# A change to a kernel

A Trainium2 kernel in Tile for eight cores. Each change is traced through the code before it is run; then its result is given, and at the end why.

## The inputs

From the reference program:

~~~python
D_MODEL = 1024
BATCH = 1
SEQ = 2048
DEPTH = 1
HEAD_DIM = 64
A_HEADS = 6
A_WIDTH = A_HEADS * HEAD_DIM
GMLP_CHUNK = 128
POOL_WINDOWS = (2, 4, 8, 16)
B_GROUPS = len(POOL_WINDOWS)
B_GROUP_DIM = 64
B_WIDTH = B_GROUPS * B_GROUP_DIM
DILATED_CONFIGS = ((128, 1), (512, 4), (2048, 16))
C_HEADS_PER_GROUP = 2
C_GROUPS = len(DILATED_CONFIGS)
C_HEADS = C_GROUPS * C_HEADS_PER_GROUP
C_WIDTH = C_HEADS * HEAD_DIM
C_OUT_WIDTH = C_HEADS_PER_GROUP * HEAD_DIM
MIX_WIDTH = A_WIDTH + B_WIDTH + C_WIDTH
IN_WIDTH = 2 * A_WIDTH + B_WIDTH + 3 * C_WIDTH
OUT_WIDTH = A_WIDTH + B_WIDTH + C_OUT_WIDTH
N_BUCKETS = 32
MAX_DISTANCE = 1024
MEM_LEN = 256
X_HEADS = 4
X_HEAD_DIM = D_MODEL // X_HEADS
D_FF = 128 * ((8 * D_MODEL // 3 + 127) // 128)
CONV_WIDTH = 3
EPS = 1e-6
NEG_INF = -1e30
kernel_name = "hybrid_gmlp_pool_dilated_encoder"
~~~

The reference program's inputs, by name, type and shape, before any split over the cores:

~~~text
x: bfloat16 [1, 2048, 1024]
mem: bfloat16 [1, 256, 1024]
rel_table: bfloat16 [32, 6]
mem_norm_g: bfloat16 [1024]
norm_mix_g: bfloat16 [1, 1024]
w_in: bfloat16 [1, 1024, 2176]
b_in: bfloat16 [1, 2176]
gmlp_v_g: bfloat16 [1, 6, 64]
gmlp_w_s: bfloat16 [1, 6, 128, 128]
gmlp_b_s: bfloat16 [1, 6, 128]
pool_w: bfloat16 [1, 4, 64, 64]
pool_b: bfloat16 [1, 4, 64]
pool_scale: bfloat16 [1, 256]
w_out: bfloat16 [1, 768, 1024]
b_out: bfloat16 [1, 1024]
norm_mem_g: bfloat16 [1, 1024]
xattn_w_q: bfloat16 [1, 1024, 1024]
xattn_w_kv: bfloat16 [1, 1024, 2048]
xattn_w_o: bfloat16 [1, 1024, 1024]
xattn_b_o: bfloat16 [1, 1024]
norm_ffn_g: bfloat16 [1, 1024]
ffn_w_up: bfloat16 [1, 1024, 5632]
ffn_b_up: bfloat16 [1, 5632]
ffn_conv_w: bfloat16 [1, 3, 5632]
ffn_conv_b: bfloat16 [1, 5632]
ffn_w_down: bfloat16 [1, 2816, 1024]
ffn_b_down: bfloat16 [1, 1024]
final_norm_g: bfloat16 [1024]
~~~

## The kernel

This version passes the check below.

~~~python
import contextlib
import functools
import math
import numpy as np
import ml_dtypes
from concourse import mybir
import concourse.bass as bass
from concourse.libnrt import TRN2_NUM_CORES_PER_NODE, PhysicalAddress, get_dma_mask_from_physical, logical_to_physical_core_id
BF = mybir.dt.bfloat16
F32 = mybir.dt.float32
HF = mybir.dt.float16
ACT = mybir.ActivationFunctionType
ALU = mybir.AluOpType
AX = mybir.AxisListType
GROUPS = [list(range(8))]
EPS = 1e-6
NEG = -1e30
FT = 22
SYNC = mybir.DependencyInfo(mybir.DependencyClass.Sync, mybir.DependencyReason.DATA)
def input_shard_spec():
    return {"x": (None, ("core_a", "core_b", "hbm"), None)}
def _bucket(rel):
    nb = 16
    ret = (rel > 0).astype(np.int32) * nb
    n = np.abs(rel)
    large = 8 + (np.log(np.maximum(n, 1) / 8) / math.log(1024 / 8) * 8).astype(np.int32)
    large = np.minimum(large, nb - 1)
    return ret + np.where(n < 8, n, large)
TW = (640, 320, 144)
T0 = (0, 640, 960)
def _onehot(g, c=0):
    first = (-320, -128, -15 - 16 * c)[g]
    delta = np.arange(TW[g]) + first
    ok = np.abs(delta) <= 64
    b = _bucket(delta * (1, 4, 16)[g])
    idx = np.arange(TW[g])
    out = np.zeros((33, TW[g]), np.float32)
    out[b[ok], idx[ok]] = 1.0
    out[32, idx[~ok]] = NEG
    return out
@functools.cache
def _route(node, phys):
    at = [logical_to_physical_core_id(lg, node, trn_type="TRN2") for lg in range(TRN2_NUM_CORES_PER_NODE)]
    lg = at.index(phys)
    first = lg - lg % 8
    root = at[first]
    masks = [get_dma_mask_from_physical(p, root) for p in at[first:first + 8]]
    return lg % 8, root, masks[lg % 8], sum(bin(m).count("1") for m in masks)
def _percore():
    out = np.zeros((8, 128, 40), np.float32)
    wins = (2, 4, 8, 16)
    pos = np.arange(2048)
    for c in range(8):
        for t in range(2):
            for half in range(2):
                w = wins[2 * t + half]
                cnt = np.clip(pos + w // 2, 0, 2048) - np.clip(pos - w // 2, 0, 2048)
                corr = 1.0 / cnt
                rows = slice(64 * half, 64 * half + 64)
                out[c, rows, 8 * t:8 * t + 8] = corr[256 * c:256 * c + 8]
                out[c, rows, 16 + 8 * t:24 + 8 * t] = corr[256 * c + 248:256 * c + 256]
        out[c, :, 32] = NEG if c == 0 else 0.0
        out[c, :, 33] = NEG if c == 7 else 0.0
        out[c, :, 34] = 0.0 if c == 0 else 1.0
        out[c, :, 35] = 0.0 if c == 7 else 1.0
        out[c, :, 36] = -1.0 if c == 0 else 0.0
        out[c, :, 37] = -1.0 if c == 7 else 0.0
        for half in range(2):
            out[c, 64 * half:64 * half + 64, 38] = 1.0 / wins[half]
            out[c, 64 * half:64 * half + 64, 39] = 1.0 / wins[2 + half]
    return out
def kernel(tc, ins, outs):
    nc = tc.nc
    V, S, P, T = nc.vector, nc.scalar, nc.gpsimd, nc.tensor
    pid = nc.partition_id()
    ident_d = nc.inline_tensor(np.eye(128).astype(ml_dtypes.bfloat16), name="ident_c")
    oh_s = np.concatenate([_onehot(0), _onehot(1)], 1).astype(ml_dtypes.bfloat16)
    oh_c = np.stack([_onehot(2, c) for c in range(8)]).astype(ml_dtypes.bfloat16)
    onehot_d = nc.inline_tensor(oh_s, name="onehot_c")
    onehot2_d = nc.inline_tensor(oh_c, name="onehot2_c")
    percore_d = nc.inline_tensor(_percore(), name="percore_c")
    def after(inst, *deps):
        for d in deps:
            tc.add_manual_dep(inst.ins, d.ins.name, SYNC, reason="order")
        return inst
    es = contextlib.ExitStack()
    with es:
        one = es.enter_context(tc.tile_pool(name="one", bufs=1))
        ring = es.enter_context(tc.tile_pool(name="ring", bufs=8))
        ntmp = es.enter_context(tc.tile_pool(name="ntmp", bufs=2))
        dram = es.enter_context(tc.tile_pool(name="dram", bufs=1, space=bass.MemoryType.DRAM))
        ps = es.enter_context(tc.psum_pool(name="ps", bufs=4))
        ps2s = contextlib.ExitStack()
        ps2 = ps2s.enter_context(tc.psum_pool(name="ps2", bufs=2))
        def bank(dt=F32):
            return ps.tile([128, 512 if dt == F32 else 1024], dt, name="bank", tag="bank")
        def bank2():
            return ps2.tile([128, 2, 512], F32, name="bank2", tag="bank2")
        mixes = contextlib.ExitStack()
        mix = mixes.enter_context(tc.tile_pool(name="mix", bufs=1))
        tmp = mixes.enter_context(tc.tile_pool(name="tmp", bufs=2))
        ENG = mybir.EngineType
        order = contextlib.ExitStack()
        order.enter_context(tc.manual_schedule(engines={ENG.PE, ENG.Activation, ENG.DVE, ENG.Pool, ENG.SP}))
        def vrow(name):
            return ins[name][:].flatten().rearrange("(r c) -> r c", c=128)
        warm = mix.tile([128, 512], BF, name="warm")
        V.memset(warm[:], 1.0)
        tabx = mix.tile([33, 6], BF, name="tabx")
        V.memset(tabx[:], 1.0)
        ident = one.tile([128, 128], BF, name="ident")
        S.dma_start(out=ident[:], in_=ident_d[:, :])
        x = ins["x"][0]
        xb = mix.tile([128, 2, 1024], BF, name="xb")
        for t in range(2):
            nc.sync.dma_start(out=xb[:, t, :], in_=x[128 * t:128 * t + 128, :])
        rowsA = mix.tile([25, 128], BF, name="rowsA")
        S.dma_start(out=rowsA[0:8, :], in_=vrow("norm_mix_g"))
        S.dma_start(out=rowsA[8:25, :], in_=vrow("b_in"))
        w_in = ins["w_in"][0].rearrange("(k p) c -> p k c", p=128)
        def load_win(c0, n, dep=()):
            w = ring.tile([128, 8, 512], BF, name="wr", tag="wr")
            after(nc.sync.dma_start(out=w[:, :, 0:n], in_=w_in[:, :, c0:c0 + n]), *dep)
            return w
        w_k = load_win(1408, 384)
        w_v = load_win(1792, 384)
        w_q = load_win(1024, 384)
        w_z = load_win(768, 256)
        oh = mix.tile([33, 1104], BF, name="oh")
        S.dma_start(out=oh[:, 0:960], in_=onehot_d[:, :])
        P.dma_start(out=tabx[0:32, :], in_=ins["rel_table"][:, :])
        P.dma_start(out=oh[:, 960:1104], in_=onehot2_d[bass.ds(pid, 1), :, :].rearrange("o p c -> (o p) c"))
        pc = one.tile([128, 40], F32, name="pc")
        P.dma_start(out=pc[:], in_=percore_d[bass.ds(pid, 1), :, :].rearrange("o p c -> (o p) c"))
        offs = {}
        rowsC = mix.tile([31, 128], BF, name="rowsC")
        r = 0
        cdma = []
        for nm, n in (("gmlp_v_g", 3), ("pool_b", 2), ("pool_scale", 2), ("mem_norm_g", 8), ("norm_mem_g", 8), ("norm_ffn_g", 8)):
            offs[nm] = (r, r + n)
            cdma.append((rowsC[r:r + n, :], vrow(nm)))
            r += n
        for o, i in cdma[:4]:
            P.dma_start(out=o, in_=i)
        kvb0 = mix.tile([128, 10, 2, 2, 64], HF, name="kvb0")
        kvb1 = mix.tile([128, 2, 11, 256], HF, name="kvb1")
        kvb2 = mix.tile([128, 2, 8, 256], HF, name="kvb2")
        zxa = mix.tile([128, 10, 2, 2, 8], HF, name="zxa")
        hxa = one.tile([128, 10, 16], HF, name="hxa")
        mall = one.tile([128, 8, 512], HF, name="mall")
        mhalf = one.tile([128, 12], F32, name="mhalf")
        V.memset(mhalf[:], -0.5)
        V.memset(kvb0[:, 0:10:9], 0.0)
        V.memset(zxa[:, 0:10:9], 0.0)
        V.memset(hxa[:, 0:10:9, :], 0.0)
        V.memset(kvb1[:, :, 0, :], 0.0)
        V.memset(kvb1[:, :, 9:11, :], 0.0)
        idh = one.tile([128, 128], HF, name="idh")
        V.tensor_copy(out=idh[:], in_=ident[:])
        cces = contextlib.ExitStack()
        cc = cces.enter_context(tc.collective(replica_groups=GROUPS, shared_outs=[kvb0[:], kvb1[:], kvb2[:], zxa[:], mall[:], hxa[:]], sems=6))
        qblk = [mix.tile([128, 4, 2, 64], HF, name=f"qblk{g}") for g in range(2)]
        qblk.append(mix.tile([128, 4, 4, 2, 16, 4], HF, name="qblk2"))
        for qb in qblk:
            V.memset(qb[:], 0.0)
        def norm_sq(ss, xt, half, n=512):
            junk = ntmp.tile([128, 1024], BF, name="junk", tag="junk", bufs=1)
            S.activation(junk[:, 0:n], xt, ACT.Square, scale=1.0 / 32, accum_out=ss[:, half:half + 1])
        def new_ss():
            return ntmp.tile([128, 2], F32, name="ss", tag="ss", bufs=4)
        def norm_rs(ss, halves=2):
            rs = ntmp.tile([128, 1], F32, name="rs", tag="rs", bufs=4)
            if halves == 2:
                V.scalar_tensor_tensor(rs[:], ss[:, 0:1], EPS, ss[:, 1:2], ALU.add, ALU.add)
            else:
                V.tensor_scalar(rs[:], ss[:, 0:1], EPS, None, ALU.add)
            P.tensor_tensor(rs[:], rs[:], mhalf[:, 0:1], ALU.pow)
            return rs
        def norm_hn(xt, rs):
            h = ntmp.tile([128, 1024], HF, name="hn", tag="hn")
            for kk in range(2):
                V.tensor_scalar(h[:, 512 * kk:512 * kk + 512], xt[:, 512 * kk:512 * kk + 512], rs[:], None, ALU.mult)
            return h
        def norm_tr(h):
            pt = bank(HF)
            ptv = pt[:].rearrange("p (k c) -> p k c", k=8)
            for k in range(8):
                T.transpose(ptv[:, k, :], h[:, 128 * k:128 * k + 128], idh[:])
            return ptv
        def norm_g(ptv, dst, g):
            for kk in range(2):
                sl = slice(4 * kk, 4 * kk + 4)
                V.tensor_tensor(dst[:, sl, :], ptv[:, sl, :], g[:, sl].unsqueeze(2).broadcast_to([128, 4, 128]), ALU.mult)
        pw = bank()
        for _ in range(9):
            T.matmul(pw[:], warm[:, 0:128], warm[:], start=True, stop=True)
        VA = one.tile([128, 25], F32, name="VA")
        pt = bank(BF)
        T.transpose(pt[:, 0:25], rowsA[:], ident[0:25, 0:25])
        V.tensor_copy(out=VA[:], in_=pt[:, 0:25])
        bin_ = VA[:, 8:25]
        hT = mix.tile([128, 8, 256], HF, name="hT")
        sss = [new_ss(), new_ss()]
        rss, hs, pts = [], [], []
        for t in range(2):
            norm_sq(sss[t], xb[:, t, :], 0, 1024)
        for t in range(2):
            rss.append(norm_rs(sss[t], 1))
        for t in range(2):
            hs.append(norm_hn(xb[:, t, :], rss[t]))
        tz = mix.tile([2, 1104], BF, name="tz")
        def dummy(n):
            for _ in range(n):
                T.matmul(pw[:, 0:128], warm[:, 0:128], warm[:, 0:128], start=True, stop=True)
        def tz_rows():
            pb2 = bank2()
            T.matmul(pb2[0:2, 0, :], tabx[:, 0:2], oh[:, 0:512], start=True, stop=True)
            T.matmul(pb2[0:2, 1, 0:128], tabx[:, 0:2], oh[:, 512:640], start=True, stop=True)
            S.copy(tz[:, 0:640], pb2[0:2].rearrange("p a b -> p (a b)")[:, 0:640])
            pb = bank()
            T.matmul(pb[0:2, 0:320], tabx[:, 2:4], oh[:, 640:960], start=True, stop=True)
            S.copy(tz[:, 640:960], pb[0:2, 0:320])
        def tz_core():
            pb = bank()
            T.matmul(pb[0:2, 0:144], tabx[:, 4:6], oh[:, 960:1104], start=True, stop=True)
            S.copy(tz[:, 960:1104], pb[0:2, 0:144])
        tz_rows()
        dummy(6)
        pts.append(norm_tr(hs[0]))
        dummy(4)
        pts.append(norm_tr(hs[1]))
        dummy(10)
        norm_g(pts[0], hT[:, :, 0:128], VA[:, 0:8])
        V.tensor_tensor(hT[:, 0:4, 128:256], pts[1][:, 0:4, :], VA[:, 0:4].unsqueeze(2).broadcast_to([128, 4, 128]), ALU.mult)
        for k in range(4, 8):
            S.activation(hT[:, k, 128:256], pts[1][:, k, :], ACT.Copy, scale=VA[:, k:k + 1])
        def bcast(name, n, c0=0, dep=None):
            t = (one if n == 1024 else mix).tile([128, n], BF, name="bc_" + name)
            after(P.dma_start(out=t[:], in_=bass.AP(tensor=ins[name][:].tensor, offset=c0, ap=[[0, 128], [1, n]])), *([dep] if dep else []))
            return t
        for o, i in cdma[4:]:
            P.dma_start(out=o, in_=i)
        bv = bcast("b_in", 384, 384)
        win0 = mix.tile([128, 2, 6, 64], HF, name="win0")
        kve = mix.tile([128, 2, 2, 64], HF, name="kve")
        kvl = {g: mix.tile([128, 2, 256], HF, name=f"kvl{g}") for g in (1, 2)}
        zt = [mix.tile([128, 272], F32, name=f"z{t}") for t in range(2)]
        ze = mix.tile([128, 2, 2, 8], HF, name="ze")
        def proj(w, c0, n=256):
            pb = bank()
            for k in range(8):
                T.matmul(pb[:, 0:n], w[:, k, c0:c0 + 128], hT[:, k, 0:n], start=k == 0, stop=k == 7)
            return pb
        trig = {}
        for g in (2, 1, 0):
            for v, w in ((0, w_k), (1, w_v)):
                pb = proj(w, 128 * g)
                ci = (1408 if v == 0 else 1792) // 128 + g
                dst = win0[:, v, 1:5, :].rearrange("p a b -> p (a b)") if g == 0 else kvl[g][:, v, :]
                kv_done = S.activation(dst, pb[:, 0:256], ACT.Identity, bias=bin_[:, ci:ci + 1])
                if g == 0:
                    V.tensor_copy(out=kve[:, v], in_=win0[:, v, 1:5:3, :])
                if g == 2 and v == 0:
                    tz_core()
            if g == 2:
                inc = cc.remote_dma_broadcast_einops(kvb2[:], kvl[2][:], remote_sem=cc.sems[0], repeat="R p v f -> S p v R f")
            elif g == 1:
                inc = cc.remote_dma_broadcast_einops(kvb1[:, :, 1:9, :], kvl[1][:], remote_sem=cc.sems[1], repeat="R p v f -> S p v R f")
            else:
                inc = cc.remote_dma_broadcast_einops(kvb0[:, 1:9].rearrange("p r v s c -> p r (v s c)"), kve[:].rearrange("p v s c -> p (v s c)"), remote_sem=cc.sems[2], repeat="R p f -> S p R f")
            trig[g] = kv_trig = cc.last_trigger
        tzd = dram.tile([2, 1104], BF, name="tzd")
        nc.sync.dma_start(out=tzd[:], in_=tz[:])
        bias0 = mix.tile([128, 4, 384], BF, name="bias0")
        bias1 = mix.tile([128, 384], BF, name="bias1")
        tt = tzd[:].tensor
        to = tzd[:].offset
        for h in range(2):
            rows = slice(64 * h, 64 * h + 64)
            base = to + h * 1104
            nc.sync.dma_start(out=bias0[rows, :, :], in_=bass.AP(tensor=tt, offset=base + 4, ap=[[4, 64], [-1, 4], [1, 384]]))
            nc.sync.dma_start(out=bias1[rows, 0:256], in_=bass.AP(tensor=tt, offset=base + 641, ap=[[1, 64], [1, 256]]))
            nc.sync.dma_start(out=bias1[rows, 256:384], in_=bass.AP(tensor=tt, offset=base + 960, ap=[[1, 16], [0, 4], [1, 128]]))
        for i, kb in enumerate((kvb2, kvb1, kvb0)):
            cc.wait_inc(cc.sems[i], inc, acquire=[kb[:]])
        def later(inst):
            return after(inst, kv_trig)
        w_gv = load_win(384, 384, dep=[kv_done])
        w_u = load_win(0, 384, dep=[kv_done])
        for g in (2, 1, 0):
            pb = proj(w_q, 128 * g)
            for h in range(2):
                sl = slice(64 * h, 64 * h + 64)
                bq = bin_[sl, 8 + g:9 + g]
                if g < 2:
                    pv = pb[:, 0:256].rearrange("p (r j) -> p j r", j=4)
                    V.tensor_scalar(qblk[g][sl, :, h, ::-1], pv[sl], bq, 0.125, ALU.add, ALU.mult)
                else:
                    pv = pb[:, 0:256].rearrange("p (i b j) -> p b j i", b=4, j=4)
                    for b in range(4):
                        V.tensor_scalar(qblk[g][sl, :, b, h, ::-1, 3 - b], pv[sl, b], bq, 0.125, ALU.add, ALU.mult)
        qf = [qblk[g][:].rearrange("p j h r -> p j (h r)") for g in range(2)]
        q2 = qblk[2][:].rearrange("p j b h i c -> p j b (h i c)")
        for t in range(2):
            pb = proj(w_z, 128 * t)
            S.activation(zt[t][:, 8:264], pb[:, 0:256], ACT.Identity, bias=bin_[:, 6 + t:7 + t])
            V.tensor_copy(out=ze[:, t, 0, :], in_=zt[t][:, 8:16])
            V.tensor_copy(out=ze[:, t, 1, :], in_=zt[t][:, 256:264])
        zinc = cc.remote_dma_broadcast_einops(zxa[:, 1:9].rearrange("p r t s c -> p r (t s c)"), ze[:].rearrange("p t s c -> p (t s c)"), remote_sem=cc.sems[3], repeat="R p f -> S p R f")
        z_trig = cc.last_trigger
        cc.wait_inc(cc.sems[3], zinc, acquire=[zxa[:]])
        b_out = bcast("b_out", 1024)
        rowsB = mix.tile([88, 3, 128], BF, name="rowsB")
        P.dma_start(out=rowsB[0:44, 0, :], in_=vrow("ffn_b_up"))
        P.dma_start(out=rowsB[44:88, 0, :], in_=vrow("ffn_conv_b"))
        P.dma_start(out=rowsB[0:88, 1, :], in_=vrow("ffn_conv_w")[0:88])
        P.dma_start(out=rowsB[0:44, 2, :], in_=vrow("ffn_conv_w")[88:132])
        wsr = mix.tile([128, 6, 128], BF, name="wsr")
        P.dma_start(out=wsr[:], in_=ins["gmlp_w_s"][0].rearrange("h p q -> p h q"))
        bs = mix.tile([128, 3, 128], BF, name="bs")
        for h in range(2):
            P.dma_start(out=bs[64 * h:64 * h + 64, :, :], in_=bass.AP(tensor=ins["gmlp_b_s"][:].tensor, offset=128 * h, ap=[[0, 64], [256, 3], [1, 128]]))
        wpool = mix.tile([128, 2, 64], BF, name="wpool")
        for h in range(2):
            P.dma_start(out=wpool[64 * h:64 * h + 64, :, :], in_=bass.AP(tensor=ins["pool_w"][:].tensor, offset=4096 * h, ap=[[64, 64], [8192, 2], [1, 64]]))
        k1v = kvb1[:].rearrange("p v r t -> p v (r t)").rearrange("p v (n f) -> p v n f", f=4)
        k2v = kvb2[:].rearrange("p v r t -> p v (r t)").rearrange("p v (n f) -> p v n f", f=16)
        v2 = mix.tile([128, 16, 128], HF, name="v2")
        for q4 in range(2):
            pt = bank(HF)
            for r8 in range(8):
                T.transpose(pt[:, 128 * r8:128 * r8 + 128], k2v[:, 1, :, 8 * q4 + r8], idh[:])
            (S.copy if q4 == 0 else V.tensor_copy)(v2[:, 8 * q4:8 * q4 + 8, :].rearrange("p a b -> p (a b)"), pt[:])
        v1 = mix.tile([128, 8, 128], HF, name="v1")
        pt = bank(HF)
        for j in range(4):
            for m in range(2):
                T.transpose(pt[:, 128 * (2 * j + m):128 * (2 * j + m) + 128], k1v[:, 1, bass.ds(pid * 64 + 128 * m, 128), j], idh[:])
        S.copy(v1[:].rearrange("p a b -> p (a b)"), pt[:])
        V.tensor_copy(out=win0[:, :, 0, :].unsqueeze(1), in_=kvb0[:, bass.ds(pid, 1), :, 1, :])
        V.tensor_copy(out=win0[:, :, 5, :].unsqueeze(1), in_=kvb0[:, bass.ds(pid + 2, 1), :, 0, :])
        w0 = win0[:].rearrange("p v a b -> p v (a b)")
        v0 = mix.tile([128, 3, 128], HF, name="v0")
        pt = bank(HF)
        for m in range(3):
            T.transpose(pt[:, 128 * m:128 * m + 128], w0[:, 1, 128 * m:128 * m + 128], idh[:])
        S.copy(v0[:].rearrange("p a b -> p (a b)"), pt[:, 0:384])
        for c, k in ((0, 32), (320, 33)):
            V.tensor_scalar(bias0[:, :, c:c + 64], bias0[:, :, c:c + 64], pc[:, k:k + 1], None, ALU.add)
        for c, k in ((0, 32), (128, 33)):
            V.tensor_scalar(bias1[:, c:c + 64], bias1[:, c:c + 64], pc[:, k:k + 1], None, ALU.add)
        yT = mix.tile([128, 6, 256], HF, name="yT")
        yc = yT[:, 5, :].rearrange("p (r j) -> p j r", j=4)
        at = {}
        mark = {}
        def scores(j):
            sp = bank2()
            mark[j] = T.matmul(sp[:, 0, 0:384], ident[:], bias0[:, j, :], start=True, stop=False)
            T.matmul(sp[:, 0, 0:384], qf[0][:, j], w0[:, 0, :], start=False, stop=True)
            T.matmul(sp[:, 1, 0:256], ident[:], bias1[:, 0:256], start=True, stop=False)
            T.matmul(sp[:, 1, 0:256], qf[1][:, j], k1v[:, 0, bass.ds(pid * 64, 256), j], start=False, stop=True)
            T.matmul(sp[:, 1, 256:384], ident[:], bias1[:, 256:384], start=True, stop=False)
            for b in range(4):
                T.matmul(sp[:, 1, 256:384], q2[:, j, b], k2v[:, 0, :, 4 * b + j], start=False, stop=b == 3)
            nm = tmp.tile([128, 1], F32, name="nm", tag="nm")
            V.tensor_reduce(nm[:], sp[:, :, 0:384], AX.XY, ALU.max, negate=True)
            at[j] = (sp, nm)
        def expo(j):
            sp, nm = at[j]
            pe = tmp.tile([128, 2, 384], HF, name="pe", tag="pe")
            l = tmp.tile([128, 1], F32, name="l", tag="l")
            S.activation(pe[:], sp[:, :, 0:384], ACT.Exp, bias=nm[:], accum_out=l[:])
            pe = pe[:].rearrange("p a b -> p (a b)")
            V.reciprocal(l[:], l[:])
            V.tensor_scalar(pe, pe, l[:], None, ALU.mult)
            at[j] = pe
        def trans(j, copy=S.copy):
            pe = at[j]
            pt = bank(HF)
            for m in range(6):
                T.transpose(pt[:, 128 * m:128 * m + 128], pe[:, 128 * m:128 * m + 128], idh[:])
            pT = tmp.tile([128, 6, 128], HF, name="pT", tag="pT")
            copy(pT[:].rearrange("p a b -> p (a b)"), pt[:, 0:768])
            at[j] = pT
        def values(j):
            pT = at[j]
            po = bank()
            for m in range(3):
                T.matmul(po[:, 0:128], v0[:, m, :], pT[:, m, :], start=m == 0, stop=False)
            for m in range(2):
                T.matmul(po[:, 0:128], v1[:, 2 * j + m, :], pT[:, 3 + m, :], start=False, stop=False)
            for b in range(4):
                T.matmul(po[:, 3 - b:128:4], v2[:, 4 * b + j, :], pT[:, 5, 3 - b:128:4], start=False, stop=b == 3)
            for h in range(2):
                sl = slice(64 * h, 64 * h + 64)
                V.tensor_copy(out=yc[sl, j, ::-1], in_=po[sl, 64 * h:64 * h + 64])
        zv = mix.tile([128, 2, 384], F32, name="zv")
        vn = mix.tile([128, 2, 384], HF, name="vn")
        ur = mix.tile([128, 3, 256], F32, name="ur", tag="ur")
        uT = mix.tile([128, 3, 256], HF, name="uT")
        def gate_v(t):
            pb = bank()
            for k in range(8):
                T.matmul(pb[:, 0:384], hT[:, k, 128 * t:128 * t + 128], w_gv[:, k, 0:384], start=k == 0, stop=k == 7)
            V.tensor_tensor(zv[:, t, :], pb[:, 0:384], bv[:], ALU.add)
        def gate_u(m):
            pb = proj(w_u, 128 * m)
            V.tensor_scalar(ur[:, m, :], pb[:, 0:256], bin_[:, m:m + 1], None, ALU.add)
        wsT = mix.tile([128, 6, 128], BF, name="wsT")
        def ws_tr():
            pt = bank(BF)
            for h in range(6):
                T.transpose(pt[:, 128 * h:128 * h + 128], wsr[:, h, :], ident[:])
            S.copy(wsT[:].rearrange("p h q -> p (h q)"), pt[:, 0:768])
        VC = one.tile([128, 31], F32, name="VC")
        gvec = {nm: VC[:, a:b] for nm, (a, b) in offs.items()}
        pbs = one.tile([128, 2], F32, name="pbs")
        VB = one.tile([128, 220], F32, name="VB")
        def vec_tr():
            pt = bank(BF)
            T.transpose(pt[:, 0:31], rowsC[:], ident[0:31, 0:31])
            V.tensor_copy(out=VC[:], in_=pt[:, 0:31])
            V.tensor_tensor(pbs[:], gvec["pool_b"], gvec["pool_scale"], ALU.mult)
        def conv_tr():
            pt = bank(BF)
            T.transpose(pt[:, 0:88], rowsB[0:88, 0, :], ident[0:88, 0:88])
            T.transpose(pt[:, 88:176], rowsB[0:88, 1, :], ident[0:88, 0:88])
            T.transpose(pt[:, 176:220], rowsB[0:44, 2, :], ident[0:44, 0:44])
            S.copy(VB[:], pt[:, 0:220])
        pls = {}
        def pool_sums(t):
            z = zt[t]
            V.tensor_copy(out=z[:, 0:8].unsqueeze(1), in_=zxa[:, bass.ds(pid, 1), t, 1, :])
            V.tensor_copy(out=z[:, 264:272].unsqueeze(1), in_=zxa[:, bass.ds(pid + 2, 1), t, 0, :])
            a = tmp.tile([128, 272], F32, name="za", tag="za", bufs=1)
            b = tmp.tile([128, 272], F32, name="zb", tag="zb", bufs=2)
            P.tensor_tensor(a[:, 1:272], z[:, 0:271], z[:, 1:272], ALU.add)
            if t == 0:
                P.tensor_copy(out=b[0:64, 8:264], in_=a[0:64, 8:264])
                P.tensor_tensor(b[64:128, 8:264], a[64:128, 7:263], a[64:128, 9:265], ALU.add)
            else:
                P.tensor_tensor(b[:, 2:271], a[:, 1:270], a[:, 3:272], ALU.add)
                P.tensor_tensor(a[:, 4:269], b[:, 2:267], b[:, 6:271], ALU.add)
                P.tensor_copy(out=b[0:64, 8:264], in_=a[0:64, 8:264])
                P.tensor_tensor(b[64:128, 8:264], a[64:128, 4:260], a[64:128, 12:268], ALU.add)
            pls[t] = b
        def pool_out(t):
            z, b = zt[t], pls[t]
            pl = tmp.tile([128, 256], HF, name="pl", tag="pl")
            e = tmp.tile([128, 16], F32, name="zed", tag="zed")
            V.scalar_tensor_tensor(pl[:], b[:, 8:264], pc[:, 38 + t:39 + t], z[:, 8:264], ALU.mult, ALU.subtract)
            V.tensor_tensor(e[:, 0:8], b[:, 8:16], pc[:, 8 * t:8 * t + 8], ALU.mult)
            V.tensor_tensor(pl[:, 0:8], e[:, 0:8], z[:, 8:16], ALU.subtract)
            V.tensor_tensor(e[:, 8:16], b[:, 256:264], pc[:, 16 + 8 * t:24 + 8 * t], ALU.mult)
            V.tensor_tensor(pl[:, 248:256], e[:, 8:16], z[:, 256:264], ALU.subtract)
            pls[t] = pl
        def pool_mm(t):
            pl = pls[t]
            p0, p1 = bank(), bank()
            for h, pp in ((0, p0), (1, p1)):
                sl = slice(64 * h, 64 * h + 64)
                T.matmul(pp[sl, 0:256], wpool[sl, t, :], pl[sl, :], start=True, stop=True)
                S.activation(yT[sl, 3 + t, :], pp[sl, 0:256], ACT.Identity, bias=pbs[sl, t:t + 1], scale=gvec["pool_scale"][sl, t:t + 1])
        mT = mix.tile([128, 8, 256], HF, name="mT")
        mloc = mix.tile([128, 2, 256], HF, name="mloc")
        mst = {}
        def mem_sq(t):
            ss = mst[t] = new_ss()
            norm_sq(ss, memb[:, t, :], 0, 1024)
        def mem_hn(t):
            mst[t] = norm_hn(memb[:, t, :], norm_rs(mst[t], 1))
        def mem_T(t, on_act):
            ptv = norm_tr(mst[t])
            if on_act:
                for k in range(8):
                    S.activation(mT[:, k, 128 * t:128 * t + 128], ptv[:, k, :], ACT.Copy, scale=gvec["mem_norm_g"][:, k:k + 1])
            else:
                norm_g(ptv, mT[:, :, 128 * t:128 * t + 128], gvec["mem_norm_g"])
        def mem_k():
            pb = bank()
            for k in range(8):
                T.matmul(pb[:, 0:256], wkv[:, k, 0, :], mT[:, k, :], start=k == 0, stop=k == 7)
            S.copy(mloc[:, 0, :], pb[:, 0:256])
        def mem_v():
            pb = bank()
            for t in range(2):
                for k in range(8):
                    T.matmul(pb[:, 128 * t:128 * t + 128], mT[:, k, 128 * t:128 * t + 128], wkv[:, k, 1, :], start=k == 0, stop=k == 7)
            return S.copy(mloc[:, 1, :], pb[:, 0:256])
        vec_tr()
        scores(0)
        memb = mix.tile([128, 2, 1024], BF, name="memb", tag="memb")
        after(nc.sync.dma_start(out=memb[:], in_=ins["mem"][0].rearrange("(t p) d -> p t d", p=128)), mark[0])
        wkv = mix.tile([128, 8, 2, 128], BF, name="wkv")
        w_kv = ins["xattn_w_kv"][0].rearrange("(k p) c -> p k c", p=128)
        for v in range(2):
            after(nc.sync.dma_start(out=wkv[:, :, v, :], in_=w_kv[:, :, bass.ds(pid * 128 + 1024 * v, 128)]), mark[0])
        def load_rows(name, k0, n, pool=ring, tag="wr", dep=None):
            w = pool.tile([128, 4, 1024], BF, name="wr", tag=tag)
            src = ins[name][0].rearrange("(k p) c -> p k c", p=128)
            after(nc.sync.dma_start(out=w[:, 0:n, :], in_=src[:, k0:k0 + n, :]), dep or kv_trig)
            return w
        wo1 = [load_rows("w_out", 0, 4, dep=mark[0]), load_rows("w_out", 4, 2, dep=mark[0])]
        scores(1)
        expo(0)
        expo(1)
        gate_v(0)
        trans(0)
        scores(2)
        gate_v(1)
        wq = []
        for i in range(2):
            w = ring.tile([128, 8, 512], BF, name="wr", tag="wr")
            after(nc.sync.dma_start(out=w[:], in_=ins["xattn_w_q"][0].rearrange("(k p) c -> p k c", p=128)[:, :, 512 * i:512 * i + 512]), mark[2])
            wq.append(w)
        expo(2)
        values(0)
        pool_sums(0)
        pool_sums(1)
        trans(1)
        scores(3)
        mem_sq(0)
        gate_u(0)
        values(1)
        expo(3)
        trans(2)
        mem_hn(0)
        mem_sq(1)
        gate_u(1)
        ws_tr()
        gate_u(2)
        values(2)
        mem_hn(1)
        trans(3, V.tensor_copy)
        xf = one.tile([128, 2, 1024], F32, name="xf")
        for t in range(2):
            P.tensor_tensor(xf[:, t, :], xb[:, t, :], b_out[:], ALU.add)
        s12 = mix.tile([128, 12], F32, name="s12")
        def gate_norm(t):
            s6 = s12[:, 6 * t:6 * t + 6]
            sq = mix.tile([128, 384], F32, name="sq", tag="sq", bufs=2)
            S.activation(sq[:], zv[:, t, :], ACT.Square, scale=0.125)
            V.tensor_reduce(s6, sq[:].rearrange("p (h e) -> p h e", h=6), AX.X, ALU.add)
            V.tensor_scalar(s6, s6, EPS, None, ALU.add)
            P.tensor_tensor(s6, s6, mhalf[:, 0:6], ALU.pow)
        def gate_vn(t):
            V.tensor_tensor(vn[:, t, :].rearrange("p (h e) -> p h e", h=6), zv[:, t, :].rearrange("p (h e) -> p h e", h=6), s12[:, 6 * t:6 * t + 6].unsqueeze(2).broadcast_to([128, 6, 64]), ALU.mult)
        def gate_out(t):
            ts = slice(128 * t, 128 * t + 128)
            pb = bank()
            for hp in range(3):
                for h in range(2):
                    T.matmul(pb[64 * h:64 * h + 64, 128 * hp:128 * hp + 128], vn[:, t, (2 * hp + h) * 64:(2 * hp + h) * 64 + 64], wsT[:, 2 * hp + h, :], start=True, stop=True)
            sg = tmp.tile([128, 3, 128], F32, name="sg", tag="sg", bufs=1)
            for hp in range(3):
                V.scalar_tensor_tensor(sg[:, hp, :], pb[:, 128 * hp:128 * hp + 128], gvec["gmlp_v_g"][:, hp:hp + 1], bs[:, hp, :], ALU.mult, ALU.add)
                P.tensor_tensor(yT[:, hp, ts], sg[:, hp, :], uT[:, hp, ts], ALU.mult)
        def gate_act(t):
            S.activation(zv[:, t, :], zv[:, t, :], ACT.Gelu_apprx_tanh)
            gate_norm(t)
        gate_act(0)
        gate_act(1)
        S.activation(uT[:], ur[:], ACT.Gelu_apprx_tanh)
        mem_T(0, False)
        values(3)
        mem_T(1, True)
        gate_vn(0)
        pool_out(0)
        pool_out(1)
        gate_vn(1)
        pool_mm(0)
        pool_mm(1)
        def rows_mm(pp, lhs, w, t, c, ks, first, last):
            for k in ks:
                T.matmul(pp[c][:], lhs[:, k, 128 * t:128 * t + 128], w[k // 4][:, k % 4, 512 * c:512 * c + 512], start=k == first, stop=k == last)
        def resid(pp, t, c, ss):
            cs = slice(512 * c, 512 * c + 512)
            V.tensor_tensor(xf[:, t, cs], pp[c][:], xf[:, t, cs], ALU.add)
            norm_sq(ss, xf[:, t, cs], c)
        ps2s.close()
        ps3 = es.enter_context(tc.psum_pool(name="ps3", bufs=4))
        def half():
            return ps3.tile([128, 512], F32, name="half", tag="half")
        h2T = one.tile([128, 8, 256], HF, name="h2T")
        ss0, ss1 = new_ss(), new_ss()
        pp0, pp1 = [half(), half()], [half(), half()]
        for c in range(2):
            rows_mm(pp0, yT, wo1, 0, c, (5, 3, 4), 5, 2)
        gate_out(0)
        for c in range(2):
            rows_mm(pp1, yT, wo1, 1, c, (5, 3, 4), 5, 2)
        gate_out(1)
        for c in range(2):
            rows_mm(pp0, yT, wo1, 0, c, (0, 1, 2), 5, 2)
            resid(pp0, 0, c, ss0)
        hn0 = norm_hn(xf[:, 0, :], norm_rs(ss0))
        mem_k()
        m_done = mem_v()
        inc = cc.remote_dma_broadcast_einops(mall[:], mloc[:].rearrange("p a b -> p (a b)"), remote_sem=cc.sems[4], repeat="R p f -> S p R f")
        m_trig = cc.last_trigger
        cc.wait_inc(cc.sems[4], inc, acquire=[mall[:]])
        wo2 = [load_rows("xattn_w_o", 0, 4, dep=m_done), load_rows("xattn_w_o", 4, 4, dep=m_done)]
        for c in range(2):
            rows_mm(pp1, yT, wo1, 1, c, (0, 1, 2), 5, 2)
            resid(pp1, 1, c, ss1)
        pt0 = norm_tr(hn0)
        conv_tr()
        norm_g(pt0, h2T[:, :, 0:128], gvec["norm_mem_g"])
        hn1 = norm_hn(xf[:, 1, :], norm_rs(ss1))
        b_o = bcast("xattn_b_o", 1024, dep=m_done)
        b_down = bcast("ffn_b_down", 1024, dep=m_done)
        fg = bcast("final_norm_g", 1024, dep=m_done)
        for t in range(2):
            P.tensor_tensor(xf[:, t, :], xf[:, t, :], b_o[:], ALU.add)
        bup, cb = VB[:, 0:44], VB[:, 44:88]
        cw = [VB[:, 88 + 44 * i:132 + 44 * i] for i in range(3)]
        cbb = one.tile([128, 44], F32, name="cbb")
        P.tensor_tensor(cbb[:], cw[0], cw[1], ALU.add)
        P.tensor_tensor(cbb[:], cbb[:], cw[2], ALU.add)
        P.tensor_tensor(cbb[:], cbb[:], bup, ALU.mult)
        P.tensor_tensor(cbb[:], cbb[:], cb, ALU.add)
        corr = one.tile([128, 44, 2], F32, name="corr")
        for i, c in ((0, 0), (1, 2)):
            P.tensor_tensor(corr[:, :, i], cw[c], bup, ALU.mult)
            P.tensor_scalar(corr[:, :, i], corr[:, :, i], pc[:, 36 + i:37 + i], None, ALU.mult)
        mixes.close()
        post = es.enter_context(tc.tile_pool(name="post", bufs=1, reuse_waits="tile"))
        tmp = es.enter_context(tc.tile_pool(name="tmp2", bufs=2, reuse_waits="tile"))
        KT = mall[:, :, 0:256]
        VM = mall[:, :, 256:512].rearrange("p r (m c) -> p r m c", m=2)
        qT = post.tile([128, 8, 256], HF, name="qT")
        oT = post.tile([128, 8, 256], HF, name="oT")
        h3T = post.tile([128, 8, 258], HF, name="h3T")
        xa = {}
        def xq(t, mm):
            ts = slice(128 * t, 128 * t + 128)
            pb = bank()
            for m in range(4):
                for k in range(8):
                    T.matmul(pb[:, 128 * m:128 * m + 128], wq[mm][:, k, 128 * m:128 * m + 128], h2T[:, k, ts], start=k == 0, stop=k == 7)
            (S.copy if mm == 0 or t == 1 else V.tensor_copy)(qT[:, 4 * mm:4 * mm + 4, ts], pb[:].rearrange("p (m c) -> p m c", m=4))
        def xscores(t):
            ts = slice(128 * t, 128 * t + 128)
            sps = [half(), half()]
            spv = [sp[:].rearrange("p (h c) -> p h c", h=2) for sp in sps]
            for h in range(4):
                for k in range(2):
                    T.matmul(spv[h // 2][:, h % 2, :], qT[:, 2 * h + k, ts], KT[:, 2 * h + k, :], start=k == 0, stop=k == 1)
            xa[t] = spv
        def xsoft(t):
            spv = xa[t]
            mx = tmp.tile([128, 4], F32, name="mx", tag="mx")
            l4 = tmp.tile([128, 4], F32, name="l4", tag="l4")
            pe = tmp.tile([128, 4, 256], HF, name="pe4", tag="pe4")
            for hh in range(2):
                V.tensor_reduce(mx[:, 2 * hh:2 * hh + 2], spv[hh], AX.X, ALU.max)
            V.tensor_scalar(mx[:], mx[:], -1.0 / 16, None, ALU.mult)
            xa[t] = spv, mx, l4, pe
        def xexp(t):
            spv, mx, l4, pe = xa[t]
            for h in range(4):
                S.activation(pe[:, h, :], spv[h // 2][:, h % 2, :], ACT.Exp, bias=mx[:, h:h + 1], scale=1.0 / 16, accum_out=l4[:, h:h + 1])
        def xscale(t):
            spv, mx, l4, pe = xa[t]
            V.reciprocal(l4[:], l4[:])
            for h in range(4):
                V.tensor_scalar(pe[:, h, :], pe[:, h, :], l4[:, h:h + 1], None, ALU.mult)
            xa[t] = pe
        def xtrans(t):
            pe = xa[t]
            pt = bank(HF)
            for h in range(4):
                for m in range(2):
                    T.transpose(pt[:, 128 * (2 * h + m):128 * (2 * h + m) + 128], pe[:, h, 128 * m:128 * m + 128], idh[:])
            pT = tmp.tile([128, 8, 128], HF, name="pT8", tag="pT8")
            S.copy(pT[:, 0:4].rearrange("p a b -> p (a b)"), pt[:, 0:512])
            V.tensor_copy(out=pT[:, 4:8].rearrange("p a b -> p (a b)"), in_=pt[:, 512:1024])
            return pT
        def xvalues(t, pT, copy=S.copy):
            ts = slice(128 * t, 128 * t + 128)
            for hh in range(2):
                pb = bank()
                for q in range(4):
                    h, e = 2 * hh + q // 2, q % 2
                    for m in range(2):
                        T.matmul(pb[:, 128 * q:128 * q + 128], VM[:, 2 * h + e, m, :], pT[:, 2 * h + m, :], start=m == 0, stop=m == 1)
                (copy if hh == 0 else V.tensor_copy)(oT[:, 4 * hh:4 * hh + 4, ts], pb[:].rearrange("p (m c) -> p m c", m=4))
        xq(0, 0)
        pt1 = norm_tr(hn1)
        norm_g(pt1, h2T[:, :, 128:256], gvec["norm_mem_g"])
        xq(0, 1)
        xq(1, 0)
        xscores(0)
        xsoft(0)
        xexp(0)
        xq(1, 1)
        xscores(1)
        xscale(0)
        xsoft(1)
        pT_0 = xtrans(0)
        xexp(1)
        xvalues(0, pT_0, V.tensor_copy)
        xscale(1)
        hx = post.tile([128, 16], HF, name="hx")
        hxv = hx[:].rearrange("p (k s) -> p k s", s=2)
        pp0, pp1 = [half(), half()], [half(), half()]
        ss0, ss1 = new_ss(), new_ss()
        rows_mm(pp0, oT, wo2, 0, 0, range(8), 0, 7)
        pT_1 = xtrans(1)
        S.activation(mhalf[:, 11:12], mhalf[:, 10:11], ACT.Silu)
        resid(pp0, 0, 0, ss0)
        rows_mm(pp0, oT, wo2, 0, 1, range(4), 0, 7)
        xvalues(1, pT_1)
        rows_mm(pp0, oT, wo2, 0, 1, range(4, 8), 0, 7)
        resid(pp0, 0, 1, ss0)
        hn0 = norm_hn(xf[:, 0, :], norm_rs(ss0))
        rows_mm(pp1, oT, wo2, 1, 0, range(8), 0, 7)
        resid(pp1, 1, 0, ss1)
        rows_mm(pp1, oT, wo2, 1, 1, range(4), 0, 7)
        pt0 = norm_tr(hn0)
        norm_g(pt0, h3T[:, :, 1:129], gvec["norm_ffn_g"])
        V.tensor_copy(out=hxv[:, :, 0:1], in_=h3T[:, :, 1:2])
        rows_mm(pp1, oT, wo2, 1, 1, range(4, 8), 0, 7)
        resid(pp1, 1, 1, ss1)
        hn1 = norm_hn(xf[:, 1, :], norm_rs(ss1))
        w_up = ins["ffn_w_up"][0].rearrange("(k p) (s f) -> p k s f", p=128, s=2)
        gT = post.tile([128, FT, 256], BF, name="gT")
        def load_up(m2):
            wu = ring.tile([128, 8, 2, 256], BF, name="wu", tag="wr")
            for s in range(2):
                after(nc.sync.dma_start(out=wu[:, :, s, :], in_=w_up[:, :, s, 256 * m2:256 * m2 + 256]), m_done if m2 < 4 else h_trig)
            return wu
        wus = [load_up(i) for i in range(4)]
        pre = {}
        def pre_mm(keys, cols):
            for m, s in keys:
                for k in range(8):
                    T.matmul(pre[m, s][:, cols], wus[m // 2][:, k, s, 128 * (m % 2):128 * (m % 2) + 128], h3T[:, k, cols], start=k == 0, stop=k == 7)
        LEFT, RIGHT, EDGES = slice(1, 129), slice(129, 257), slice(0, 258, 257)
        for m, s in ((0, 0), (0, 1), (1, 0)):
            pre[m, s] = bank()[:]
        pre[1, 1], pre[2, 0] = half()[:], half()[:]
        ALLP = list(pre)
        pre_mm(ALLP, LEFT)
        pt1 = norm_tr(hn1)
        norm_g(pt1, h3T[:, :, 129:257], gvec["norm_ffn_g"])
        V.tensor_copy(out=hxv[:, :, 1:2], in_=h3T[:, :, 256:257])
        inc = cc.remote_dma_broadcast_einops(hxa[:, 1:9, :], hx[:], remote_sem=cc.sems[5], repeat="R p f -> S p R f")
        h_trig = cc.last_trigger
        cc.wait_inc(cc.sems[5], inc, acquire=[hxa[:]])
        cces.close()
        for t in range(2):
            P.tensor_tensor(xf[:, t, :], xf[:, t, :], b_down[:], ALU.add)
        pre[2, 1], pre[3, 0] = half()[:], half()[:]
        new = [(2, 1), (3, 0)]
        pre_mm(new, LEFT)
        pre_mm(ALLP + new, RIGHT)
        hxav = hxa[:].rearrange("p r (k s) -> p r k s", s=2)
        V.tensor_copy(out=h3T[:, :, 0:1].rearrange("p k o -> p o k"), in_=hxav[:, bass.ds(pid, 1), :, 1])
        V.tensor_copy(out=h3T[:, :, 257:258].rearrange("p k o -> p o k"), in_=hxav[:, bass.ds(pid + 2, 1), :, 0])
        pre_mm(ALLP + new, EDGES)
        order.close()
        for m in range(FT):
            if m % 2 == 0 and m >= 8:
                wus.append(load_up(m // 2))
            res = []
            for s in range(2):
                if (m, s) in pre:
                    pb = pre[m, s]
                else:
                    pb = (bank if s == 0 else half)()
                    for k in range(8):
                        T.matmul(pb[:, 0:258], wus[m // 2][:, k, s, 128 * (m % 2):128 * (m % 2) + 128], h3T[:, k, :], start=k == 0, stop=k == 7)
                ci = 22 * s + m
                a = tmp.tile([128, 256], F32, name="ca", tag="ca", bufs=4)
                S.activation(a[:], pb[:, 1:257], ACT.Identity, bias=cbb[:, ci:ci + 1], scale=cw[1][:, ci:ci + 1])
                ae = a[:, 0:256:255]
                P.tensor_tensor(ae, ae, corr[:, ci, :], ALU.add)
                V.scalar_tensor_tensor(a[:], pb[:, 0:256], cw[0][:, ci:ci + 1], a[:], ALU.mult, ALU.add)
                a2 = tmp.tile([128, 256], BF, name="ca2", tag="ca2", bufs=4)
                V.scalar_tensor_tensor(a2[:], pb[:, 2:258], cw[2][:, ci:ci + 1], a[:], ALU.mult, ALU.add)
                res.append(a2)
            sl = tmp.tile([128, 256], BF, name="sl", tag="sl")
            S.activation(sl[:], res[0][:], ACT.Silu)
            P.tensor_tensor(gT[:, m, :], sl[:], res[1][:], ALU.mult)
        wd = [load_rows("ffn_w_down", 4 * i, 4 if i < 5 else 2, pool=post, tag=f"wd{i}", dep=h_trig) for i in range(6)]
        out = outs[0][0].rearrange("(r t p) d -> t p r d", r=8, t=2)
        oall = [[ring.tile([128, 4, 1024], BF, name="oall", tag="wr") for _ in range(2)] for _ in range(2)]
        for t in range(2):
            for o in oall[t]:
                (V if t == 0 else P).memset(o[:], 0.0)
        with tc.collective(replica_groups=GROUPS, shared_outs=[o[:] for pair in oall for o in pair], sems=2) as cc:
            for t in range(2):
                ts = slice(128 * t, 128 * t + 128)
                pp = [half(), half()]
                ss = new_ss()
                xg = tmp.tile([128, 1024], F32, name="xg", tag="xg", bufs=1)
                for c in range(2):
                    cs = slice(512 * c, 512 * c + 512)
                    for m in range(FT):
                        T.matmul(pp[c][:], gT[:, m, ts], wd[m // 4][:, m % 4, cs], start=m == 0, stop=m == FT - 1)
                    resid(pp, t, c, ss)
                    V.tensor_tensor(xg[:, cs], xf[:, t, cs], fg[:, cs], ALU.mult)
                rs = norm_rs(ss)
                ob = tmp.tile([128, 1024], BF, name="ob", tag="ob")
                V.tensor_scalar(ob[:, 0:512], xg[:, 0:512], rs[:], None, ALU.mult)
                S.activation(ob[:, 512:1024], xg[:, 512:1024], ACT.Copy, scale=rs[:])
                for arm in tc.SwitchCoreId([mybir.EngineType.Pool], n=256):
                    rank, root, mask, total = _route(arm.node_id_4 & 1, arm.pa.phys)
                    to = PhysicalAddress.from_phys(root)
                    cc.remote_dma(oall[t][rank // 4][:, rank % 4, :], ob[:], remote_sem=cc.sems[t], pid=to.pnc, routing_id=to.rid, dma_engine_mask=mask)
                    if rank == 0:
                        cc.wait_inc(cc.sems[t], total, acquire=[o[:] for o in oall[t]])
                for q in range(2):
                    (nc.sync if q == 0 else S).dma_start(out=out[t][:, 4 * q:4 * q + 4, :], in_=oall[t][q][:])
~~~

## The check

Each version is built for the chip and then run in the instruction-level simulator with its race detector on. The run must end, and the outputs must be finite and agree with the reference within bounds. A version can fail by a data race, a semaphore race, a deadlock, NaN or inf, wrong values, a read of memory that it has not written, or a refusal by the build. The simulator fills memory that was never written with NaN and refuses most reads of bytes that still belong to an earlier tile. Tile gives a tile its slot at its first write; tiles of one tag take their slots in the order in which the code first writes them, while other ready work may be reordered; a deadlock over slots is found when the kernel is built.

## Change 1, to the kernel above

~~~diff
--- before.py
+++ after.py
@@ -785,31 +785,67 @@
             P.tensor_tensor(gT[:, m, :], sl[:], res[1][:], ALU.mult)
         wd = [load_rows("ffn_w_down", 4 * i, 4 if i < 5 else 2, pool=post, tag=f"wd{i}", dep=h_trig) for i in range(6)]
         out = outs[0][0].rearrange("(r t p) d -> t p r d", r=8, t=2)
-        oall = [[ring.tile([128, 4, 1024], BF, name="oall", tag="wr") for _ in range(2)] for _ in range(2)]
-        for t in range(2):
-            for o in oall[t]:
-                (V if t == 0 else P).memset(o[:], 0.0)
-        with tc.collective(replica_groups=GROUPS, shared_outs=[o[:] for pair in oall for o in pair], sems=2) as cc:
-            for t in range(2):
-                ts = slice(128 * t, 128 * t + 128)
-                pp = [half(), half()]
-                ss = new_ss()
-                xg = tmp.tile([128, 1024], F32, name="xg", tag="xg", bufs=1)
-                for c in range(2):
-                    cs = slice(512 * c, 512 * c + 512)
-                    for m in range(FT):
-                        T.matmul(pp[c][:], gT[:, m, ts], wd[m // 4][:, m % 4, cs], start=m == 0, stop=m == FT - 1)
-                    resid(pp, t, c, ss)
-                    V.tensor_tensor(xg[:, cs], xf[:, t, cs], fg[:, cs], ALU.mult)
-                rs = norm_rs(ss)
-                ob = tmp.tile([128, 1024], BF, name="ob", tag="ob")
-                V.tensor_scalar(ob[:, 0:512], xg[:, 0:512], rs[:], None, ALU.mult)
-                S.activation(ob[:, 512:1024], xg[:, 512:1024], ACT.Copy, scale=rs[:])
-                for arm in tc.SwitchCoreId([mybir.EngineType.Pool], n=256):
+        g0 = [ring.tile([128, 4, 1024], BF, name="g0", tag="wr") for _ in range(2)]
+        g1 = [ring.tile([128, 8, 512], BF, name="g1a", tag="wr"), ring.tile([128, 8, 256], BF, name="g1b", tag="wr")]
+        g2 = ring.tile([128, 8, 129], F32, name="g2", tag="wr")
+        gat = g0 + g1 + [g2]
+        for i, o in enumerate(gat):
+            (P if i == 1 else V).memset(o[:], 0.0)
+        ob = tmp.tile([128, 1024], BF, name="ob", tag="ob")
+        xe = tmp.tile([128, 768], BF, name="xe", tag="xe", bufs=1)
+        xl = tmp.tile([128, 129], F32, name="xl", tag="xl", bufs=1)
+        with tc.collective(replica_groups=GROUPS, shared_outs=[o[:] for o in gat], sems=4) as cc, tc.manual_schedule(engines={ENG.PE, ENG.Activation, ENG.DVE, ENG.Pool, ENG.SP}):
+            def send(i, place, src, acq):
+                for arm in tc.SwitchCoreId([ENG.Pool], n=256):
                     rank, root, mask, total = _route(arm.node_id_4 & 1, arm.pa.phys)
                     to = PhysicalAddress.from_phys(root)
-                    cc.remote_dma(oall[t][rank // 4][:, rank % 4, :], ob[:], remote_sem=cc.sems[t], pid=to.pnc, routing_id=to.rid, dma_engine_mask=mask)
-                    if rank == 0:
-                        cc.wait_inc(cc.sems[t], total, acquire=[o[:] for o in oall[t]])
-                for q in range(2):
-                    (nc.sync if q == 0 else S).dma_start(out=out[t][:, 4 * q:4 * q + 4, :], in_=oall[t][q][:])
+                    cc.remote_dma(place(rank), src, remote_sem=cc.sems[i], pid=to.pnc, routing_id=to.rid, dma_engine_mask=mask)
+                    if rank == 0 and acq:
+                        for j, tiles in acq:
+                            cc.wait_inc(cc.sems[j], total, acquire=[o[:] for o in tiles])
+            def down(t, lo, n, ss, i):
+                cs = slice(lo, lo + n)
+                pb = half()
+                for m in range(FT):
+                    T.matmul(pb[:, 0:n], gT[:, m, 128 * t:128 * t + 128], wd[m // 4][:, m % 4, cs], start=m == 0, stop=m == FT - 1)
+                V.tensor_tensor(xf[:, t, cs], pb[:, 0:n], xf[:, t, cs], ALU.add)
+                norm_sq(ss, xf[:, t, cs], i, n)
+            def gain(dst, t, lo, n):
+                V.tensor_tensor(dst, xf[:, t, lo:lo + n], fg[:, lo:lo + n], ALU.mult)
+            ss = new_ss()
+            xg = tmp.tile([128, 1024], F32, name="xg", tag="xg", bufs=1)
+            for c in range(2):
+                down(0, 512 * c, 512, ss, c)
+                gain(xg[:, 512 * c:512 * c + 512], 0, 512 * c, 512)
+            rs = norm_rs(ss)
+            V.tensor_scalar(ob[:, 0:608], xg[:, 0:608], rs[:], None, ALU.mult)
+            S.activation(ob[:, 608:1024], xg[:, 608:1024], ACT.Copy, scale=rs[:])
+            send(0, lambda r: g0[r // 4][:, r % 4, :], ob[:], [])
+            ss = ntmp.tile([128, 3], F32, name="ss3", tag="ss3", bufs=1)
+            down(1, 0, 512, ss, 0)
+            gain(xe[:, 0:512], 1, 0, 512)
+            send(1, lambda r: g1[0][:, r, :], xe[:, 0:512], [(0, g0)])
+            for q in range(2):
+                nc.sync.dma_start(out=out[0][:, 4 * q:4 * q + 4, :], in_=g0[q][:])
+            down(1, 512, 256, ss, 1)
+            gain(xe[:, 512:768], 1, 512, 256)
+            V.scalar_tensor_tensor(ss[:, 0:1], ss[:, 0:1], EPS, ss[:, 1:2], ALU.add, ALU.add)
+            send(2, lambda r: g1[1][:, r, :], xe[:, 512:768], [])
+            down(1, 768, 256, ss, 2)
+            gain(xg[:, 768:1024], 1, 768, 256)
+            rs = xl[:, 128:129]
+            V.tensor_tensor(rs, ss[:, 0:1], ss[:, 2:3], ALU.add)
+            P.tensor_tensor(rs, rs, mhalf[:, 0:1], ALU.pow)
+            V.tensor_scalar(xl[:, 0:128].bitcast(BF), xg[:, 768:1024], rs, None, ALU.mult)
+            send(3, lambda r: g2[:, r, :], xl[:], [(1, [g1[0]]), (2, [g1[1]]), (3, [g2])])
+            nc.sync.dma_start(out=out[1][:, :, 768:1024], in_=g2[:, :, 0:128].bitcast(BF))
+            def rscale(r):
+                return g2[:, r, 128:129]
+            for r in range(8):
+                V.tensor_scalar(g1[1][:, r, :], g1[1][:, r, :], rscale(r), None, ALU.mult)
+            nc.sync.dma_start(out=out[1][:, :, 512:768], in_=g1[1][:])
+            for r in range(4):
+                V.tensor_scalar(g1[0][:, r, :], g1[0][:, r, :], rscale(r), None, ALU.mult)
+                S.activation(g1[0][:, 4 + r, :], g1[0][:, 4 + r, :], ACT.Copy, scale=rscale(4 + r))
+            nc.sync.dma_start(out=out[1][:, 0:4, 0:512], in_=g1[0][:, 0:4, :])
+            S.dma_start(out=out[1][:, 4:8, 0:512], in_=g1[0][:, 4:8, :])
~~~

### Trace

1. The diff in order.
   - `oall` (four 8 KiB tiles, tag `wr`) becomes `g0` x2, `g1a`, `g1b` and `g2` (fp32 `[128, 8, 129]`), all tag `wr`. Memsets go to Pool for index 1 and to DVE for the rest.
   - `ob` moves up. New `xe` (bf16, 768) and `xl` (fp32, 129), both `bufs=1`.
   - The collective takes five shared outputs and 4 semaphores, with a manual schedule inside it.
   - `send` splits the remote write from the wait: sem 0 is waited in send 1, and sems 1 to 3 in send 3.
   - `down` and `gain` replace the `c` loop. Row tile 1 goes in column pieces 512, 256, 256 with `ss3` of three columns.
   - Row scales travel in `g2[:, r, 128:129]`, and the root multiplies `g1` after the gather.
   - Output DMAs are cut by column.

2. Slots. Do five gather tiles fit the ring? Tag `wr` has 8 slots of the largest tile: 8*512*2 = 8192 B. `g0` is 4*1024*2 = 8192, `g1a` 8192, `g1b` 4096, `g2` 8*129*4 = 4128. None enlarges the slot. Eleven `wu` tiles precede them. The five memsets take slots whose readers are earlier `wu` matmuls or projections, and none of those readers waits on a gather tile. No cycle arises.

3. Space. `ss3` lands in `ntmp`, which is open during the mix phase. That phase is tight, so it is added up with 32-byte padding: `one` 31456, ring 65536, `ntmp` 6400, `mix` about 96992, `tmp` 12224, together 212608 B. The usable part is about 208 KiB = 212992 B. `ss3` adds 32 B, giving 212640, which stays below. In the late phase `xe` adds 1536 B and `xl` 544 B to a total near 196 KiB, so about 10 KiB remain.

4. PSUM. `down` calls `half()` five times on `ps3` with four slots. The fifth takes the slot of an earlier bank whose only reader was the DVE add. That add precedes it and needs nothing later. The widest output is 512 fp32 = one bank, and each group runs start at m = 0 to stop at m = 21.

5. Indices of the down projection. `wd[m // 4][:, m % 4, cs]`: m = 0 gives wd[0] row 0; m = 10 gives wd[2] row 2; m = 21 gives wd[5] row 1, and wd[5] holds two rows. `cs` is 0:512 and 512:1024 for t = 0, then 0:512, 512:768 and 768:1024 for t = 1, so every column of `xf` is covered once.

6. Norm of tile 1. Is any column of `ss3` read unwritten? `norm_sq(..., i, n)` writes columns 0, 1, 2 through `accum_out`. The merge `V.scalar_tensor_tensor(ss[:, 0:1], ss[:, 0:1], EPS, ss[:, 1:2]...)` follows the first two, and `V.tensor_tensor(rs, ss[:, 0:1], ss[:, 2:3], ALU.add)` follows the third. With scale 1/32 each sum is already divided by 1024, and EPS enters once. Pool raises to `mhalf[:, 0:1]` = -0.5; the earlier `Silu` changes column 11 only. Tile orders ACT, DVE and Pool on these bytes.

7. `xl` bytes. Column 128 is written by the DVE add and the Pool power. `xl[:, 0:128].bitcast(BF)` is 256 bf16, matching `xg[:, 768:1024]`. All 129 words exist before `send(3, ...)`. Could viewing bf16 pairs as fp32 make a NaN? The upper half of each word is a finite bf16, so its exponent is not all ones. The DMA moves fp32 to fp32, so no cast is involved.

8. Reuse of `xg`. `gain(xg[:, 768:1024], 1, ...)` overwrites columns that ACT read for `ob[:, 608:1024]`. This is a write after read on one tracked tile, hence Tile orders it. `xe[:, 512:768]` is written while send 1 may still read 0:512; the bytes are disjoint.

9. Engine legality. All Pool operands are SBUF. `g2[:, r, 128:129]` is a `[P, 1]` fp32 scalar, which the Trainium skill's Vector page allows beside a bf16 stream. `g1` is scaled exactly in place with source equal to destination, not shifted, so the two-port overlap hazard on that page does not apply. Operands start at partition 0.

10. Semaphores. Can different increments meet one wait? Send i uses only `cc.sems[i]`, once per core, and the root waits for `total`, the sum over all eight masks. Sem 0 is waited after the root's own send 1; sems 1, 2 and 3 after its send 3. Each wait demands the complete count, which the skill's DMA page requires for landed data.

11. Deadlock across cores. Root Pool program order: send 0, send 1, wait sem 0, send 2, the power, send 3, waits 1 to 3. Peers have no `wait_inc` in their arms, so past the entry handshake their sends depend only on local compute. When the root stalls on sem 0, no peer needs anything from the root. The root's DVE and PE continue; the merge and `down(1, 512...)` do not read Pool results. The Pool power comes after send 2 on the same queue and only delays.

12. Reads after the gather. `nc.sync.dma_start(out=out[0]...)` on `g0` follows `acquire` of `g0` in send 1. The reads of `g2`, `g1[1]` and `g1[0]` come after send 3, whose three waits acquire exactly those tiles. `rscale(r)` reads `g2` after that same acquire. On non-root cores the tiles hold memset zeros, 0 * 0 = 0, and nothing arrives there.

13. Peers writing before the root's memset? All five tiles are in `gat`, memset before the collective opens, and listed in `shared_outs`, so the entry handshake covers them as shared outputs. The printed lines do not show the builder's handling of `SwitchCoreId` under a manual schedule; the verdict does not rest on a guess about it.

14. Output coverage. Tile 0: r 0:4 and 4:8, all columns. Tile 1: columns 768:1024 from `g2` bitcast to `[128, 8, 256]`, 512:768 from `g1b`, 0:512 from `g1a` in two halves of r. Scaling: r = 0..7 for `g1b`; r = 0..3 on DVE and 4..7 on ACT for `g1a`. Each row is scaled once and before its DMA. The cost is a second bf16 rounding on 768 columns, at most about 2^-8 relative for the two together, small for a bf16 output.

15. Weighing. No certain fault was found. The riskiest new access is the late scaling of `g1` by `g2`. It is closed by `[(1, [g1[0]]), (2, [g1[1]]), (3, [g2])]`, which acquires each tile at full count before any read. The residual risks are the tight mix space, the nested manual schedule and the bitcast views. The forecast is a pass.

Verdict before the run: it passes the check (chance of passing: 76 in 100).

### Result

The version passed the check.

## Why change 1 passed

A near version produced NaN or inf:

~~~text
concourse.bass_interp.WorkerFailure: Worker process crashed during simulation: 3 (exit code 1), 5 (exit code 1)
Worker 3 raised bass_rust.NonfiniteError: xl_2250 has 1 nan elements, 0.0030281007751937986%
(The other workers' errors are in this exception's `raised`, and on stderr.)
~~~

From that version to this one:

~~~diff
--- before.py
+++ after.py
@@ -788,5 +788,5 @@
         g0 = [ring.tile([128, 4, 1024], BF, name="g0", tag="wr") for _ in range(2)]
         g1 = [ring.tile([128, 8, 512], BF, name="g1a", tag="wr"), ring.tile([128, 8, 256], BF, name="g1b", tag="wr")]
-        g2 = ring.tile([128, 8, 258], BF, name="g2", tag="wr")
+        g2 = ring.tile([128, 8, 129], F32, name="g2", tag="wr")
         gat = g0 + g1 + [g2]
         for i, o in enumerate(gat):
@@ -794,5 +794,5 @@
         ob = tmp.tile([128, 1024], BF, name="ob", tag="ob")
         xe = tmp.tile([128, 768], BF, name="xe", tag="xe", bufs=1)
-        xl = tmp.tile([128, 258], BF, name="xl", tag="xl", bufs=1)
+        xl = tmp.tile([128, 129], F32, name="xl", tag="xl", bufs=1)
         with tc.collective(replica_groups=GROUPS, shared_outs=[o[:] for o in gat], sems=4) as cc, tc.manual_schedule(engines={ENG.PE, ENG.Activation, ENG.DVE, ENG.Pool, ENG.SP}):
             def send(i, place, src, acq):
@@ -834,12 +834,12 @@
             down(1, 768, 256, ss, 2)
             gain(xg[:, 768:1024], 1, 768, 256)
-            rs = xl[:, 256:258].bitcast(F32)
+            rs = xl[:, 128:129]
             V.tensor_tensor(rs, ss[:, 0:1], ss[:, 2:3], ALU.add)
             P.tensor_tensor(rs, rs, mhalf[:, 0:1], ALU.pow)
-            V.tensor_scalar(xl[:, 0:256], xg[:, 768:1024], rs, None, ALU.mult)
+            V.tensor_scalar(xl[:, 0:128].bitcast(BF), xg[:, 768:1024], rs, None, ALU.mult)
             send(3, lambda r: g2[:, r, :], xl[:], [(1, [g1[0]]), (2, [g1[1]]), (3, [g2])])
-            nc.sync.dma_start(out=out[1][:, :, 768:1024], in_=g2[:, :, 0:256])
+            nc.sync.dma_start(out=out[1][:, :, 768:1024], in_=g2[:, :, 0:128].bitcast(BF))
             def rscale(r):
-                return g2[:, r, 256:258].bitcast(F32)
+                return g2[:, r, 128:129]
             for r in range(8):
                 V.tensor_scalar(g1[1][:, r, :], g1[1][:, r, :], rscale(r), None, ALU.mult)
~~~

The riskiest spot is the tail buffer, which carries 256 bf16 outputs and one fp32 row scale per partition in one tile. `xl = tmp.tile([128, 129], F32, ...)`, with the scale in `xl[:, 128:129]` and the outputs written through `xl[:, 0:128].bitcast(BF)`, keeps it right. As fp32, each output word takes its exponent from the upper bf16 of the pair, which is finite, and the scale is an ordinary fp32 number.

The near version declared `xl` as 258 bf16 and stored the scale in `xl[:, 256:258].bitcast(F32)`. The low half of an fp32 holds arbitrary mantissa bits, which can have a bf16 exponent of all ones. Worker 3's message fits: 1 NaN among 128*258 = 33024 elements is 0.0030281%. Only the dtype and the views differ.

The rule comes from the message: the simulator judges `xl` by its elements. Which instruction triggered the check is not named; likely an access of `xl` as bf16, such as the send of `xl[:]`. Worker 5's own error is not printed. `g2` receives the same bits. The near version on a chip: not run; a same-dtype copy would likely carry the bits unchanged.

The late rescaling is ordered by the `acquire=` lists on `g1[0]`, `g1[1]` and `g2`, at full totals.

The trace in hindsight. The forecast was right. Step 7 decided it: it asked whether paired bf16 could form an fp32 NaN and closed this by the finite upper half.

Step 11 is false in "wait sem 0, send 2" and "When the root stalls on sem 0": `cc.wait_inc` as called executes nothing and holds no engine; later accesses to the acquired tiles wait, here the output DMAs and rescaling. Steps 1 and 10 likewise place the waits in the sends, where the counts are only announced. Step 11's "do not read Pool results" is also too broad: `down` reads `gT`, which Pool wrote before the sends. Step 14 is false in "at most about 2^-8 relative for the two together": one bf16 rounding can reach 2^-8, so two reach about 2^-7.

Step 3's 212608 and 212640 recount correctly. Step 13 rested on an assumed entry handshake. The pass settles, in the simulator, its doubt about `SwitchCoreId` under the manual schedule and step 15's about space and the views.

To carry over. When a change packs an fp32 value and bf16 data into one tile, check which dtype the tile is declared and sent with: the low half of an fp32 can read as a bf16 NaN, while a pair of finite bf16 read as fp32 cannot.
